# A change to a kernel

A Trainium2 kernel in raw Bass. Each change is traced through the code before it is run; then its result is given, and at the end why.

## The inputs

From the reference program:

~~~python
D_MODEL = 1024
BATCH = 1
SEQ = 1024
DEPTH = 1
D_MIX = D_MODEL
MLA_HEADS = 8
QK_NOPE = 64
QK_ROPE = 32
V_HEAD = 64
Q_LORA = 256
KV_LORA = 128
ROPE_THETA = 10000.0
Q_BLOCK = 128
SG_HEADS = 8
SG_HEAD_DIM = 64
SG_CHUNK = 128
N_EXPERTS = 32
TOP_K = 4
D_EXPERT = D_MODEL
SWIGLU_LIMIT = 7.0
SWIGLU_ALPHA = 1.702
MOE_BLOCK = 128
D_PLE = 256
EPS = 1e-6
IN_COLS = Q_LORA + KV_LORA + QK_ROPE + 2 * SG_HEADS * SG_HEAD_DIM
MLA_WIDTH = MLA_HEADS * V_HEAD
SG_WIDTH = SG_HEADS * SG_HEAD_DIM
kernel_name = "hymba_mla_sgmlp_moe_sandwich_ple"
_drawn_inputs = setup_inputs
def setup_inputs(seed: int = 0) -> dict:
    key = jax.random.key(seed)
    ks = jax.random.split(key, 32)
    f32 = jnp.float32
    def nrm(k, shape, scale):
        return jax.random.normal(k, shape, f32) * scale
    def gain(k, shape):
        return 1.0 + 0.05 * jax.random.normal(k, shape, f32)
    L = DEPTH
    return {
        "x": nrm(ks[0], (BATCH, SEQ, D_MODEL), 1.0),
        "p": nrm(ks[1], (DEPTH, BATCH, SEQ, D_PLE), 1.0),
        "positions": jnp.broadcast_to(jnp.arange(SEQ, dtype=jnp.int32), (BATCH, SEQ)),
        "attn_pre_g": gain(ks[2], (L, D_MODEL)),
        "w_in": nrm(ks[3], (L, D_MODEL, IN_COLS), D_MODEL ** -0.5),
        "q_norm_g": gain(ks[4], (L, Q_LORA)),
        "w_uq": nrm(ks[5], (L, Q_LORA, MLA_HEADS, QK_NOPE + QK_ROPE), Q_LORA ** -0.5),
        "kv_norm_g": gain(ks[6], (L, KV_LORA)),
        "w_ukv": nrm(ks[7], (L, KV_LORA, MLA_HEADS, QK_NOPE + V_HEAD), KV_LORA ** -0.5),
        "sg_norm_g": gain(ks[8], (L, SG_HEADS, SG_HEAD_DIM)),
        "w_spatial": nrm(ks[9], (L, SG_HEADS, SG_CHUNK, SG_CHUNK), SG_CHUNK ** -0.5),
        "b_spatial": 1.0 + 0.1 * jax.random.normal(ks[10], (L, SG_HEADS, SG_CHUNK), f32),
        "mla_out_g": gain(ks[11], (L, MLA_WIDTH)),
        "sg_out_g": gain(ks[12], (L, SG_WIDTH)),
        "w_out": nrm(ks[13], (L, D_MIX, D_MODEL), D_MIX ** -0.5),
        "attn_post_g": gain(ks[14], (L, D_MODEL)),
        "ffn_pre_g": gain(ks[15], (L, D_MODEL)),
        "w_router": nrm(ks[16], (L, D_MODEL, N_EXPERTS), D_MODEL ** -0.5),
        "b_router": nrm(ks[17], (L, N_EXPERTS), 0.01),
        "w_gate_up": nrm(ks[18], (L, N_EXPERTS, D_MODEL, 2 * D_EXPERT), D_MODEL ** -0.5),
        "b_gate_up": nrm(ks[19], (L, N_EXPERTS, 2 * D_EXPERT), 0.02),
        "w_down": nrm(ks[20], (L, N_EXPERTS, D_EXPERT, D_MODEL), D_EXPERT ** -0.5),
        "b_down": nrm(ks[21], (L, N_EXPERTS, D_MODEL), 0.02),
        "ffn_post_g": gain(ks[22], (L, D_MODEL)),
        "w_ple_gate": nrm(ks[23], (L, D_MODEL, D_MODEL), D_MODEL ** -0.5),
        "b_ple_gate": nrm(ks[24], (L, D_MODEL), 0.02),
        "w_ple_proj": nrm(ks[25], (L, D_PLE, D_MODEL), D_PLE ** -0.5),
        "ple_norm_g": gain(ks[26], (L, D_MODEL)),
    }
def setup_inputs(seed=0):
    import zlib
    import numpy as np
    out = dict(_drawn_inputs(seed))
    spreads = {}
    factors = {'b_gate_up': 4.318, 'b_down': 4.939, 'b_ple_gate': 8.0}
    for name, (base, spread) in spreads.items():
        noise = np.random.default_rng([zlib.crc32(name.encode()), seed]).standard_normal(out[name].shape)
        drawn = base * np.exp(spread * noise) if base else spread * noise
        out[name] = __import__('jax').numpy.asarray(drawn.astype(out[name].dtype))
    for name, factor in factors.items():
        out[name] = (out[name] * factor).astype(out[name].dtype)
    return out
~~~

## The kernel

This version passes the check below. Parts that the changes do not touch are left out, as marked.

~~~python
from contextlib import ExitStack
import numpy as np
import concourse.bass as bass
from concourse import mybir
ALU = mybir.AluOpType
ACT = mybir.ActivationFunctionType
AX = mybir.AxisListType
F32 = mybir.dt.float32
F32R = mybir.dt.float32r
I32 = mybir.dt.int32
U32 = mybir.dt.uint32
P = 128
D = 1024
SEQ = 1024
T = SEQ // P
KD = D // P
H = 8
NOPE, ROPE, VH = 64, 32, 64
HR = ROPE // 2
QK = NOPE + ROPE
QL, KVL = 256, 128
QC = QL // P
A_COLS = QL + KVL + ROPE
SGW = 512
IN_COLS = A_COLS + 2 * SGW
HC = SGW // H
E = 32
TOPK = 4
F = 1024
KF = F // P
DP = 256
KP = DP // P
# ... lines 33 to 38 stand in the diff
PI_A = 6.28125
PI_B = float(TWO_PI - PI_A)
ROUND = 1.5 * 2.0 ** 23
R_MAX = 3.1415925
CT = 320
CH = -(-CT // P)
REGION = -(-SEQ // CT) * CT
MORE = TOPK * SEQ // (CT + 1)
MAX_ITEMS = E + MORE
TAB = MAX_ITEMS + 1
WIDTHS = (128, 136, 144, 160, 176, 200, 256, 320)
EMPTY = 1 << 20
N_UNITS = 12
GU_UNITS = 8
RAW = 6
Y_BANKS = (0, 1, 4)
class Chain:
    def __init__(self, m, eng, own):
# ... lines 57 to 62 left out
class Buffers:
    def __init__(self, nc, ctx):
        def sb(name, shape, dt=F32):
            return ctx.enter_context(nc.sbuf_tensor(name, shape, dt))
        self.sem = lambda name: ctx.enter_context(nc.semaphore(name))
# ... lines 68 to 73 left out
        self.h_rows = nc.dram_tensor("h_rows", [SEQ, D], F32).ap()
        self.choice_list = nc.dram_tensor("choice_list", [E * REGION, 2], I32).ap()
        self.y_choices = nc.dram_tensor("y_choices", [SEQ * TOPK, D], F32).ap()
        self.ps = ctx.enter_context(nc.psum_tensor("ps", [P, 8, 512], F32))
        xa = sb("xa", [P, T * D])
        self.xa = xa
        self.x_sb = xa[:, :].rearrange("p (t d) -> p t d", t=T)
        self.za = xa[:, 0:T * A_COLS].rearrange("p (t c) -> p t c", t=T)
        self.qT = xa[0:QK, :].rearrange("p (h s) -> p h s", h=H)
        self.junk = sb("junk", [P, D])
        self.ident = sb("ident", [P, P])
        self.causal = sb("causal", [P, P])
        self.before = sb("before", [P, P])
        self.ones = sb("ones", [P, P])
        self.gains = sb("gains", [P, 20])
        self.stat = sb("stat", [P, 160])
        self.eps = sb("eps", [P, 1])
# ... lines 91 to 97 left out
        self.b_sp = sb("b_sp", [P, H])
# ... lines 99 to 103 left out
        self.bias_cols = sb("bias_cols", [P, 2 * KF + KD, E])
        self.bias_now = sb("bias_now", [P, 2 * KF + KD])
        self.idx_next = sb("idx_next", [P, CH, 2], I32)
        self.idx_now = sb("idx_now", [P, CH, 2], I32)
        self.mix_s = self.stat[:, 128:128 + 2 * T]
        self.g_x, self.g_q, self.g_kv = self.gains[:, 0:8], self.gains[:, 8:10], self.gains[:, 10:11]
        self.g_mix = self.gains[:, 11:19]
    def open_early(self, nc, ctx):
# ... lines 112 to 116 left out
        self.w_in = ring[:, 0:n_in].rearrange("p (k n) -> p k n", k=KD)
        self.w_uq = ring[:, n_in:n_in + 1536].rearrange("p (k n) -> p k n", k=QC)
        self.w_ukv = ring[:, 13056:14080].rearrange("p (h n) -> p h n", h=H)
# ... lines 120 to 125 left out
        self.w_spT = ring[:, 8192:9216].rearrange("p (h s) -> p h s", h=H)
        self.w_sp = ring[:, 9216:10240].rearrange("p (h s) -> p h s", h=H)
        self.sg_g = ring[:, 18176:18688]
        self.w_out = ring[:, 12288:20480].rearrange("p (k n) -> p k n", k=KD)
        self.o_sb = ring[:, 20480:24576].rearrange("p (t c) -> p t c", t=T)
# ... lines 131 to 141 left out
        self.xT = work[:, 0:8192].rearrange("p (k s) -> p k s", k=KD)
        self.kT = work[0:QK, 0:8192].rearrange("p (h s) -> p h s", h=H)
        self.mixT = work[:, 0:8192].rearrange("p (k s) -> p k s", k=KD)
        self.u_sg = work[:, 8192:12288].rearrange("p (t c) -> p t c", t=T)
        self.v_sg = work[:, 12288:16384].rearrange("p (t c) -> p t c", t=T)
    def bank(self, i, rows=P):
        return self.ps[0:rows, i, :]
def columns(vector, k):
    return vector.rearrange("l (k p) -> p (l k)", k=k)
def on_all(vector):
    return vector.rearrange("l n -> (l n)").partition_broadcast(P)
def rope(v, step, x1, x2, cos, sin, tmp, signal=None):
    step(v.tensor_tensor(tmp[0], x1, cos, ALU.mult))
    step(v.tensor_tensor(tmp[1], x2, sin, ALU.mult))
    step(v.tensor_tensor(tmp[2], x2, cos, ALU.mult))
    step(v.tensor_tensor(tmp[3], x1, sin, ALU.mult))
    step(v.tensor_tensor(x1, tmp[0], tmp[1], ALU.subtract))
    step(v.tensor_tensor(x2, tmp[2], tmp[3], ALU.add), signal)
def input_projection(nc, m, x, positions, attn_pre_g, w_in, q_norm_g, w_uq, kv_norm_g, w_ukv, sg_norm_g, b_spatial,
                     mla_out_g, sg_out_g, b_router, b_gate_up, b_down):
    with ExitStack() as ctx:
        sem = m.sem
# ... lines 164 to 170 stand in the diff
        w_in_dve = sem("w_in_dve")
        biasT_psum = sem("biasT_psum")
        biasT_copied = sem("biasT_copied")
# ... lines 174 to 180 stand in the diff
        sines = sem("sines")
        z_psum = sem("z_psum")
        z_latent = sem("z_latent")
        z_gated = sem("z_gated")
        root_latent = sem("root_latent")
        latent_ready = sem("latent_ready")
        v_root = sem("v_root")
        v_gelu_squares = sem("v_gelu_squares")
        v_squared = sem("v_squared")
        latent_squares = sem("latent_squares")
        latentT_psum = sem("latentT_psum")
        latentT_copied = sem("latentT_copied")
# ... lines 193 to 199 stand in the diff
        v_squares = m.ring[:, 18688:18688 + SGW]
        eps = m.eps[:, :]
        n_bias = 2 * KF + KD
# ... lines 203 to 216 stand in the diff
        @block.gpsimd
        def _(pool):
            g = nc.gpsimd
            step = Chain(m, pool, m.pool_step)
            pool.dma_start(m.g_x, columns(attn_pre_g, KD)).then_inc(small_loaded, 16)
            pool.dma_start(m.posi[:, :], positions.rearrange("b (t p) -> p (b t)", p=P)).then_inc(small_loaded, 16)
            pool.dma_start(m.g_q, columns(q_norm_g, QC)).then_inc(small_loaded, 16)
            pool.dma_start(m.g_kv, columns(kv_norm_g, 1)).then_inc(small_loaded, 16)
            pool.dma_start(m.g_mix[:, 0:4], columns(mla_out_g, 4)).then_inc(small_loaded, 16)
            pool.dma_start(m.g_mix[:, 4:8], columns(sg_out_g, 4)).then_inc(small_loaded, 16)
            pool.dma_start(m.b_sp[:, :], b_spatial.rearrange("l h t -> t (l h)")).then_inc(small_loaded, 16)
            pool.dma_start(m.b_r[:, :], on_all(b_router)).then_inc(small_loaded, 16)
            step(g.memset(m.eps[:, :], EPS))
            step(g.memset(m.ident[:, :], 0.0))
            step(g.affine_select(out=m.ident[:, :], in_=m.ident[:, :], compare_op=ALU.not_equal, fill=1.0, base=0,
                                 pattern=[[-1, P]], channel_multiplier=1), consts_ready)
            inv = (np.float32(1.0) / np.power(np.float32(THETA), np.arange(0, ROPE, 2, dtype=np.float32)
                                              / np.float32(ROPE))).astype(np.float32)
            for i in range(HR):
                step(g.memset(m.invf[:, i:i + 1], float(inv[i])), consts_ready)
            step(g.memset(m.causal[:, :], 0.0))
            step(g.affine_select(out=m.causal[:, :], in_=m.causal[:, :], compare_op=ALU.is_ge, fill=NEG, base=0,
                                 pattern=[[-1, P]], channel_multiplier=1))
            step(g.memset(m.ones[:, :], 1.0))
            step(g.affine_select(out=m.before[:, :], in_=m.ones[:, :], compare_op=ALU.is_gt, fill=0.0, base=0,
                                 pattern=[[1, P]], channel_multiplier=-1))
            step(g.iota(m.choice_ids[:, :, :, 0], pattern=[[P, T], [0, TOPK]], base=0, channel_multiplier=1))
            step(g.iota(m.choice_ids[:, :, :, 1], pattern=[[P * TOPK, T], [1, TOPK]], base=0,
                        channel_multiplier=TOPK))
            step(g.memset(m.idx_next[:, :, :], EMPTY))
            pool.wait_ge(small_loaded, 8 * 16)
            pool.wait_ge(w_mid_loaded, 3 * 16)
            for k in range(QC):
                step(g.tensor_scalar(m.w_uq[:, k, :], m.w_uq[:, k, :], m.g_q[:, k:k + 1], None, ALU.mult))
            step(g.tensor_scalar(m.w_ukv, m.w_ukv, m.g_kv, None, ALU.mult))
        @block.scalar
# ... lines 253 to 275 stand in the diff
                step(s.activation(m.u_sg[:, t, :], m.bank(b + 1), ACT.Gelu_apprx_tanh, scale=ms[:, t:t + 1]), z_gated)
                if t >= 1:
                    act.wait_ge(v_squared, t)
                step(s.activation(v_squares, m.v_sg[:, t, :], ACT.Square), v_gelu_squares)
                act.wait_ge(latent_squares, t + 1)
                step(s.activation(lat[:, t, 0:1], lat[:, t, 0:1], ACT.Sqrt, scale=1.0 / QL, bias=eps))
                step(s.activation(lat[:, t, 1:2], lat[:, t, 1:2], ACT.Sqrt, scale=1.0 / KVL, bias=eps), root_latent)
                act.wait_ge(v_squared, t + 1)
                step(s.activation(sgs[:, t, :], sgs[:, t, :], ACT.Sqrt, scale=1.0 / HC, bias=eps), v_root)
        @block.vector
# ... lines 286 to 298 stand in the diff
            r0, r1 = m.rtmp[0][:, :, :], m.rtmp[1][:, :, :]
            wide = [P, T, HR]
            step(v.tensor_tensor(r0, m.posf[:, :].unsqueeze(2).broadcast_to(wide),
                                 m.invf[:, :].unsqueeze(1).broadcast_to(wide), ALU.mult))
            step(v.tensor_scalar(r1, r0, float(1.0 / TWO_PI), ROUND, ALU.mult, ALU.add))
            step(v.tensor_scalar(r1, r1, ROUND, None, ALU.subtract))
# ... lines 305 to 330 stand in the diff
                for a, b, c in ((0, QL, 0), (QL, QL + KVL, 1)):
                    step(v.tensor_tensor_reduce(out=m.small_row[:, 0:b - a], in0=m.za[:, t, a:b], in1=m.za[:, t, a:b],
                                                scale=1.0, scalar=0.0, op0=ALU.mult, op1=ALU.add,
                                                accum_out=lat[:, t, c:c + 1]), latent_squares if c else None)
                rope(v, step, m.za[:, t, QL + KVL:QL + KVL + HR], m.za[:, t, QL + KVL + HR:A_COLS], m.cosb[:, t, :],
                     m.sinb[:, t, :], [r[:, t, :] for r in m.rtmp])
                dve.wait_ge(v_gelu_squares, t + 1)
                step(v.tensor_reduce(out=sgs[:, t, :], in_=v_squares.rearrange("p (h c) -> p h c", h=H), op=ALU.add,
                                     axis=AX.X), v_squared)
                dve.wait_ge(root_latent, t + 1)
                step(v.reciprocal(lat[:, t, :], lat[:, t, :]))
                step(v.tensor_scalar(m.za[:, t, 0:QL], m.za[:, t, 0:QL], lat[:, t, 0:1], None, ALU.mult))
                step(v.tensor_scalar(m.za[:, t, QL:QL + KVL], m.za[:, t, QL:QL + KVL], lat[:, t, 1:2], None,
                                     ALU.mult), latent_ready)
                dve.wait_ge(v_root, t + 1)
                step(v.reciprocal(sgs[:, t, :], sgs[:, t, :]))
                grouped = m.v_sg[:, t, :].rearrange("p (h c) -> p h c", h=H)
                step(v.tensor_tensor(grouped, grouped, sgs[:, t, :].unsqueeze(2).broadcast_to([P, H, HC]), ALU.mult))
                step(v.tensor_tensor(m.v_sg[:, t, :], m.v_sg[:, t, :], m.sg_g, ALU.mult))
                if t >= 1:
                    latentT_copy(t - 1)
            latentT_copy(T - 1)
        @block.tensor
        def _(pe):
            mm, tr = nc.tensor.matmul, nc.tensor.transpose
            pe.wait_ge(consts_ready, 1)
            def transpose_biases(i):
                pe.wait_ge(biases_loaded, 32)
                for c in range(16 * i, min(16 * i + 16, n_bias)):
# ... lines 360 to 385 stand in the diff
            for t in range(T):
# ... lines 387 to 396 stand in the diff
                                  m.w_in[:, k, a:b], start=(k == 0), stop=(k == KD - 1))
                last.then_inc(z_psum, 1)
            transpose_latents(T - 1)
def attention_operands(nc, m, w_spatial):
    with ExitStack() as ctx:
        sem = m.sem
        w_sp_loaded = sem("w_sp_loaded")
        w_spT_psum = sem("w_spT_psum")
        w_spT_copied = sem("w_spT_copied")
        w_spT_masked = sem("w_spT_masked")
        q_psum = sem("q_psum")
        q_copied = sem("q_copied")
        q_roped = sem("q_roped")
        qT_psum = sem("qT_psum")
        qT_act = sem("qT_act")
        qT_dve = sem("qT_dve")
        kv_psum = sem("kv_psum")
        kv_act = sem("kv_act")
# ... lines 415 to 418 left out
        q_row = m.ring[:, 20480:20480 + 2 * H * QK].rearrange("p (b h c) -> p b h c", b=2, h=H)
        half = H // 2
        kv_jobs = [("k", h, s) for h in range(H) for s in range(2)] + [("v", t, 0) for t in range(T)]
# ... lines 422 to 425 left out
        def _(pool):
            g = nc.gpsimd
            step = Chain(m, pool, m.pool_step)
            for h in range(H):
# ... lines 430 to 464 left out
        def _(dve):
            v = nc.vector
            step = Chain(m, dve, m.dve_step)
            for t in range(T + 1):
                if t < T:
                    dve.wait_ge(q_copied, 2 * (t + 1))
                    q = q_row[:, t % 2, :, :]
                    turn = [P, H, HR]
# ... lines 473 to 475 left out
                if t >= 1:
                    dve.wait_ge(qT_psum, t)
                    step(v.tensor_copy(m.qT[:, half:H, (t - 1) * P:t * P], m.bank(5, QK).rearrange(
# ... lines 479 to 486 left out
            for h in range(H):
# ... lines 488 to 492 left out
        def _(pe):
            mm, tr = nc.tensor.matmul, nc.tensor.transpose
            pe.wait_ge(w_sp_loaded, 16)
            for i in range(2):
                for h in range(4):
                    last = tr(m.bank(6 + i)[:, h * P:(h + 1) * P], m.w_sp[:, 4 * i + h, :], m.ident[:, :])
                last.then_inc(w_spT_psum, 1)
            for t in range(T + 1):
# ... lines 501 to 509 left out
                if t >= 1:
# ... lines 511 to 514 left out
                    for h in range(H):
                        last = tr(m.bank(4 + h // half, QK)[:, (h % half) * P:(h % half + 1) * P],
# ... lines 517 to 528 left out
                last.then_inc(kv_psum, 1)
            pe.wait_ge(w_spT_masked, 2)
            for h in range(H):
                if h >= 4:
                    pe.wait_ge(sg_gated, h - 3)
                mm(m.bank(h % 4), m.w_spT[:, h, :], m.v_sg[:, :, h * HC:(h + 1) * HC], start=True,
                   stop=True).then_inc(sg_psum, 1)
def attention(nc, m, w_out, w_out_loaded, w_out_scaled):
    with ExitStack() as ctx:
        sem = m.sem
        empty_ready = sem("empty_ready")
        cleared = sem("cleared")
        scores_psum = sem("scores_psum")
        max_ready = sem("max_ready")
        probs_ready = sem("probs_ready")
        pT_psum = sem("pT_psum")
        pT_act = sem("pT_act")
        pT_dve = sem("pT_dve")
# ... lines 547 to 553 stand in the diff
        nmax, rsum, rinv = m.stat[:, 96:100], m.stat[:, 100:104], m.stat[:, 104:108]
        def wide(n):
            return sum(i >= 4 for _, i in jobs[:n])
        @block.sync
        def _(sp):
            wo = w_out.rearrange("l (k p) n -> p (l k) n", p=P)
            for k in range(0, KD, 4):
                sp.dma_start(m.w_out[:, k:k + 4, :], wo[:, k:k + 4, :]).then_inc(w_out_loaded, 16)
            sp.wait_ge(empty_ready, 1)
            sp.dma_start(m.choice_list.rearrange("(p c) o -> p (c o)", p=P), empty).then_inc(cleared, 16)
            sp.wait_ge(cleared, 16)
        @block.gpsimd
        def _(pool):
            g = nc.gpsimd
            step = Chain(m, pool, m.pool_step)
            step(g.memset(empty, EMPTY), empty_ready)
            pool.wait_ge(w_out_loaded, 32)
            for k in range(KD):
# ... lines 572 to 574 left out
        def _(act):
            s = nc.scalar
            step = Chain(m, act, m.act_step)
            def mix_square(row, c):
                step(s.activation(squares, row, ACT.Square, accum_out=m.mix_s[:, c:c + 1]), m.mix_squares)
            for n in range(N + 1):
                if n < N:
                    w = (jobs[n][1] + 1) * P
                    act.wait_ge(max_ready, n + 1)
                    if n >= 2:
                        act.wait_ge(pT_psum, n - 1)
                    if n >= 4:
                        act.wait_ge(o_ready, n - 3)
                    step(s.activation(m.probs[:, n % 2, 0:w], m.ps[:, 2 * (n % 2):2 * (n % 2) + 2, :].rearrange(
                        "p b c -> p (b c)")[:, 0:w], ACT.Exp, bias=nmax[:, n % 4:n % 4 + 1], scale=SCALE,
                        accum_out=rsum[:, n % 4:n % 4 + 1]), probs_ready)
                if n >= 1:
                    l = n - 1
                    w = min(4, jobs[l][1] + 1) * P
                    act.wait_ge(pT_psum, l + 1)
                    if l >= 2:
                        act.wait_ge(o_psum, l - 1)
                    step(s.activation(m.probsT[:, l % 2, 0:w], m.bank(4)[:, 0:w], ACT.Copy), pT_act)
                if n % T == T // 2:
# ... lines 599 to 607 stand in the diff
            step = Chain(m, dve, m.dve_step)
            for n in range(N + 2):
                if n < N:
                    i = jobs[n][1]
                    w = (i + 1) * P
                    s = m.ps[:, 2 * (n % 2):2 * (n % 2) + 2, :].rearrange("p b c -> p (b c)")
                    dve.wait_ge(scores_psum, n + 1)
                    if n >= 4:
                        dve.wait_ge(probs_ready, n - 3)
                    step(v.tensor_tensor(s[:, w - P:w], s[:, w - P:w], m.causal[:, :], ALU.add))
                    step(v.reduce_max(nmax[:, n % 4:n % 4 + 1], s[:, 0:w], AX.X))
                    step(v.tensor_scalar(nmax[:, n % 4:n % 4 + 1], nmax[:, n % 4:n % 4 + 1], -SCALE, None, ALU.mult),
                         max_ready)
                l = n - 1
                if 0 <= l < N and jobs[l][1] >= 4:
                    w = (jobs[l][1] - 3) * P
                    dve.wait_ge(pT_psum, l + 1)
                    if l >= 2:
# ... lines 626 to 628 left out
                if l >= 0:
                    h, i = jobs[l]
                    dve.wait_ge(probs_ready, l + 1)
                    step(v.reciprocal(rinv[:, l % 4:l % 4 + 1], rsum[:, l % 4:l % 4 + 1]))
                    dve.wait_ge(o_psum, l + 1)
                    step(v.tensor_scalar(m.o_sb[:, i, h * VH:(h + 1) * VH], m.bank(6 + l % 2)[:, 0:VH],
                                         rinv[:, l % 4:l % 4 + 1], None, ALU.mult), o_ready)
        @block.tensor
        def _(pe):
            mm, tr = nc.tensor.matmul, nc.tensor.transpose
            for n in range(-1, N + 1):
                if n + 1 < N:
                    l = n + 1
                    h, i = jobs[l]
# ... lines 643 to 649 left out
                if 0 <= n < N:
                    i = jobs[n][1]
# ... lines 652 to 656 left out
                    for j in range(i + 1):
                        last = tr(m.bank(4 + j // 4)[:, (j % 4) * P:(j % 4 + 1) * P],
                                  m.probs[:, n % 2, j * P:(j + 1) * P], m.ident[:, :])
                    last.then_inc(pT_psum, 1)
                if n >= 1:
                    l = n - 1
                    h, i = jobs[l]
# ... lines 664 to 672 left out
def output_and_router(nc, m, x, w_out_scaled, attn_post_g, ffn_pre_g, w_router):
    with ExitStack() as ctx:
        sem = m.sem
# ... lines 676 to 704 left out
        eps = m.eps[:, :]
        ys, xs = m.stat[:, 16:20], m.stat[:, 20:24]
# ... lines 707 to 729 left out
        def _(sp):
# ... lines 731 to 734 left out
            for t in range(T):
                sp.dma_start(m.x_sb[:, t, :], x_t[:, t, :]).then_inc(m.x_loaded[t], 16)
# ... lines 737 to 756 left out
        def _(act):
            s = nc.scalar
            step = Chain(m, act, m.act_step)
            step(s.activation(mix_s, mix_s, ACT.Sqrt, scale=1.0 / SGW, bias=eps), mix_root)
# ... lines 761 to 766 left out
            for t in range(T):
                act.wait_ge(y_psum, t + 1)
                b = 2 + 2 * (t % 2)
                step(s.activation(m.junk[:, :], m.ps[:, b:b + 2, :].rearrange("p b c -> p (b c)"), ACT.Square,
                                  accum_out=ys[:, 0:1]))
                step(s.activation(ys[:, 1:2], ys[:, 0:1], ACT.Sqrt, scale=1.0 / D, bias=eps), y_root)
                act.wait_ge(x1_ready, t + 1)
                step(s.activation(m.junk[:, :], m.x_sb[:, t, :], ACT.Square, accum_out=xs[:, 0:1]))
                step(s.activation(xs[:, 1:2], xs[:, 0:1], ACT.Sqrt, scale=1.0 / D, bias=eps), x1_root)
# ... lines 776 to 784 left out
        def _(dve):
# ... lines 786 to 788 left out
            step(v.reciprocal(mix_s, mix_s))
            def mix_norm(t):
                step(v.tensor_scalar(m.o_sb[:, t, :], m.o_sb[:, t, :], mix_s[:, t:t + 1], None, ALU.mult))
# ... lines 792 to 804 left out
            for t in range(T):
                b = 2 + 2 * (t % 2)
                dve.wait_ge(y_root, t + 1)
                step(v.reciprocal(ys[:, 2:3], ys[:, 1:2]))
# ... lines 809 to 812 left out
                step(v.tensor_tensor(m.x_sb[:, t, :], m.x_sb[:, t, :], y, ALU.add), x1_ready)
                dve.wait_ge(x1_root, t + 1)
                step(v.reciprocal(xs[:, 2:3], xs[:, 1:2]))
                if t >= 2:
                    dve.wait_ge(h_stored[t % 2], 16 * (t // 2))
                step(v.scalar_tensor_tensor(m.h_row[:, t % 2, :], m.x_sb[:, t, :], xs[:, 2:3], m.ffn_g, ALU.mult,
# ... lines 819 to 843 left out
            step(v.reciprocal(gate_sum, gate_sum))
# ... lines 845 to 883 left out
        def _(pe):
            mm, tr = nc.tensor.matmul, nc.tensor.transpose
            def transpose_mix(t):
# ... lines 887 to 890 left out
                for k in range(KD):
                    src = m.o_sb if k < 4 else m.u_sg
                    last = tr(m.bank(k // 4)[:, (k % 4) * P:(k % 4 + 1) * P],
                              src[:, t, (k % 4) * P:(k % 4 + 1) * P], m.ident[:, :])
                last.then_inc(mixT_psum, 1)
            def transpose_h(t):
# ... lines 897 to 902 left out
                for k in range(KD):
                    last = tr(m.bank(6 + k // 4)[:, (k % 4) * P:(k % 4 + 1) * P],
# ... lines 905 to 956 left out
def experts(nc, m, late, w_gate_up, w_down, p, w_ple_gate, w_ple_proj):
    with ExitStack() as ctx:
        sem = m.sem
        def sb(name, shape, dt=F32):
            return ctx.enter_context(nc.sbuf_tensor(name, shape, dt))
        unit_loaded = [sem(f"unit_loaded{r}") for r in range(RAW)]
# ... lines 963 to 965 left out
        rows_gathered = sem("rows_gathered")
# ... lines 967 to 983 left out
        raw = [sb(f"raw{r}", [P, KD, 256]) for r in range(RAW)]
        rows = sb("rows", [P, CH, D])
# ... lines 986 to 990 left out
        yT = sb("yT", [P, 3, CT])
        y_out = sb("y_out", [P, CH, D])
        block = ctx.enter_context(nc.Block())
        def class_of(eng, i):
            return eng.value_load(m.items[0:1, bass.ds(i + TAB, 1)], min_val=0, max_val=len(WIDTHS))
        def unit_used(eng, i, u):
            if u >= GU_UNITS:
                eng.wait_ge(down_psum, i * KD + 2 * (u - GU_UNITS) + 3)
            else:
                eng.wait_ge(gate_psum if u % 2 == 0 else up_psum, i * KF + u - u % 2 + 2)
        @block.sync
        def _(sp):
            def load_unit(u, expert):
                if u < GU_UNITS:
                    src = w_gate_up.rearrange("l e (k p) n -> (l e) p k n", p=P)
                    c = (u // 2) * 256 + (u % 2) * F
                else:
                    src = w_down.rearrange("l e (k p) n -> (l e) p k n", p=P)
# ... lines 1009 to 1017 stand in the diff
                after = sp.value_load(m.items[0:1, bass.ds(i + 1, 1)], min_val=0, max_val=E - 1)
                for u in range(RAW, N_UNITS + RAW):
                    unit_used(sp, i, u - RAW)
                    load_unit(u % N_UNITS, this if u < N_UNITS else after)
            with sp.Fori(0, KD) as i:
                load_item(i)
                sp.dma_start(late.w_gate[:, bass.ds(i, 1), :], w_ple_gate.rearrange(
# ... lines 1025 to 1034 stand in the diff
            sp.sem_inc(m.mark, 1)
        @block.gpsimd
        def _(pool):
            def load_index(item):
                whole = CT // P
                first = pool.value_load(m.items[0:1, bass.ds(item + 2 * TAB, 1)], min_val=0, max_val=E * REGION - CT)
                pool.dma_start(m.idx_next[:, 0:whole, :], m.choice_list[bass.ds(first, whole * P), :].rearrange(
                    "(c p) o -> p c o", p=P)).then_inc(index_loaded, 16)
                pool.dma_start(m.idx_next[0:CT - whole * P, whole, :],
                               m.choice_list[bass.ds(first + whole * P, CT - whole * P), :]
                               ).then_inc(index_loaded, 16)
            def gather():
                for c in range(CH):
                    pool.indirect_dma_start(rows[:, c, :], None, m.h_rows,
                                            bass.IndirectOffsetOnAxis(m.idx_next[:, c, 0:1], 0),
                                            bounds_check=SEQ - 1, oob_is_err=False).then_inc(rows_gathered, 16)
            pool.wait_ge(m.list_written, 16 * T * TOPK)
            load_index(0)
            pool.wait_ge(cleared, 1)
# ... lines 1054 to 1056 left out
            with pool.Fori(0, MAX_ITEMS) as i:
                with pool.If(class_of(pool, i) > 0):
                    pool.wait_ge(rows_gathered, i * (16 * CH) + 16 * CH)
# ... lines 1060 to 1069 left out
                    for c in range(CH):
# ... lines 1071 to 1073 left out
                    pool.wait_ge(y_stored, i * (16 * CH) + 16 * CH)
                    pool.sem_inc(y_free, 1)
        @block.scalar
        def _(act):
# ... lines 1078 to 1094 left out
            with act.Fori(0, MAX_ITEMS) as i:
                cls = class_of(act, i)
                with act.If(cls > 0):
                    for n in by_width(act, cls):
                        for pair in range(KF // 2):
# ... lines 1100 to 1102 left out
                            s.activation(sig[:, :, 0:n], gate[:, :, 0:n], ACT.Sigmoid,
                                         scale=ALPHA).then_inc(sigmoid_ready, 1)
# ... lines 1105 to 1110 left out
        def _(dve):
# ... lines 1112 to 1122 left out
            with dve.Fori(0, MAX_ITEMS) as i:
                cls = class_of(dve, i)
                with dve.If(cls > 0):
                    for n in by_width(dve, cls):
                        expert = dve.value_load(m.items[0:1, bass.ds(i, 1)], min_val=0, max_val=E - 1)
                        dve.wait_ge(down_read, i * KD + 2)
                        v.tensor_copy(m.bias_now[:, :], m.bias_cols[:, :, bass.ds(expert, 1)].rearrange(
# ... lines 1130 to 1157 left out
        def _(pe):
            tr = nc.tensor.transpose
            def product(bank, u, c, x, ks, n):
                for k in ks:
                    last = nc.tensor.matmul(bank[:, 0:n], raw[u % RAW][:, k, c * P:(c + 1) * P], x[:, k, 0:n],
                                            start=(k == 0), stop=(k == KD - 1))
                return last
            def unit_here(i, u):
                pe.wait_ge(unit_loaded[u % RAW], i * (16 * N_UNITS // RAW) + 16 * (u // RAW + 1))
            def transpose_rows(k):
                for c in range(CH):
                    r = min(P, CT - c * P)
                    last = tr(m.bank(2 + k % 2)[:, c * P:c * P + r], rows[0:r, c, k * P:(k + 1) * P],
                              m.ident[0:r, 0:r])
                last.then_inc(rowsT_psum, 1)
            def transpose_out(i, e, n):
# ... lines 1174 to 1176 left out
                for c in range(-(-n // P)):
                    r = min(P, n - c * P)
                    last = tr(m.bank(Y_BANKS[c], r)[:, (e % 4) * P:(e % 4 + 1) * P], yT[:, e % 3, c * P:c * P + r],
# ... lines 1180 to 1182 left out
            pe.wait_ge(rows_gathered, 16 * CH)
# ... lines 1184 to 1189 left out
            with pe.Fori(0, MAX_ITEMS) as i:
                cls = pe.snap(class_reg)
                with pe.If(cls > 0):
                    for n in by_width(pe, cls):
# ... lines 1194 to 1214 left out
                        pe.wait_ge(rows_gathered, i * (16 * CH) + 32 * CH)
# ... lines 1216 to 1231 left out
class LateWeights:
    def __init__(self, nc, ctx, m):
        both = ctx.enter_context(nc.sbuf_tensor("late_weights", [P, KD * D + KP * D + T * DP], F32))
        self.loaded = m.sem("late_loaded")
        self.w_gate = both[:, 0:KD * D].rearrange("p (k n) -> p k n", k=KD)
        self.w_proj = both[:, KD * D:(KD + KP) * D].rearrange("p (k n) -> p k n", k=KP)
        self.p_sb = both[:, (KD + KP) * D:].rearrange("p (t d) -> p t d", t=T)
def combine_and_embed(nc, m, late, ffn_post_g, b_ple_gate, ple_norm_g, out):
    with ExitStack() as ctx:
        sem = m.sem
        def sb(name, shape):
            return ctx.enter_context(nc.sbuf_tensor(name, shape, F32))
# ... lines 1244 to 1264 left out
        post_g, gate_b, norm_g = (sb(n, [P, D]) for n in ("post_g_row", "gate_b_row", "norm_g_row"))
        inT = sb("inT", [P, 2, KD, P])
        pT = sb("pT", [P, 2, KP, P])
        y_acc = sb("y_acc", [P, 2, D])
        gate_row = sb("gate_row", [P, D])
        choices = sb("choices", [P, 2, TOPK, D])
        prod = sb("prod", [P, T, D])
        block = ctx.enter_context(nc.Block())
        eps = m.eps[:, :]
        ys, gs = m.stat[:, 0:T], m.stat[:, T:2 * T]
# ... lines 1275 to 1277 left out
        def _(sp):
# ... lines 1279 to 1289 left out
            for t in range(T):
                sp.wait_ge(out_ready, t + 1)
                sp.dma_start(out_t[:, t, :], m.x_sb[:, t, :]).then_inc(out_stored, 16)
            sp.wait_ge(out_stored, 16 * T)
        @block.gpsimd
        def _(pool):
            g = nc.gpsimd
            step = Chain(m, pool, m.pool_step)
            for t in range(T):
                pool.wait_ge(embedding_ready, t + 1)
                step(g.tensor_tensor(m.x_sb[:, t, :], m.x_sb[:, t, :], prod[:, t, :], ALU.add), out_ready)
        @block.scalar
        def _(act):
            s = nc.scalar
            step = Chain(m, act, m.act_step)
            def first_choice(t):
# ... lines 1306 to 1308 left out
                step(s.activation(y_acc[:, t % 2, :], choices[:, t % 2, 0, :], ACT.Copy,
                                  scale=m.gates[:, t, 0:1]), first_ready)
            def y_rms(t):
                act.wait_ge(y_ready, t + 1)
                step(s.activation(m.junk[:, :], y_acc[:, t % 2, :], ACT.Square, accum_out=ys[:, t:t + 1]))
                step(s.activation(ys[:, t:t + 1], ys[:, t:t + 1], ACT.Sqrt, scale=1.0 / D, bias=eps), y_root)
# ... lines 1315 to 1334 left out
            for t in range(T):
# ... lines 1336 to 1344 left out
                step(s.activation(m.junk[:, :], prod[:, t, :], ACT.Square, accum_out=gs[:, t:t + 1]))
                step(s.activation(gs[:, t:t + 1], gs[:, t:t + 1], ACT.Sqrt, scale=1.0 / D, bias=eps), gated_root)
        @block.vector
        def _(dve):
            v = nc.vector
            step = Chain(m, dve, m.dve_step)
            def combine(t):
# ... lines 1352 to 1357 left out
                step(v.reciprocal(ys[:, t:t + 1], ys[:, t:t + 1]))
                step(v.scalar_tensor_tensor(y, y, ys[:, t:t + 1], post_g[:, :], ALU.mult, ALU.mult))
                step(v.tensor_tensor(m.x_sb[:, t, :], m.x_sb[:, t, :], y, ALU.add), x2_ready)
# ... lines 1361 to 1363 left out
            def finish(t):
                g = gs[:, t:t + 1]
                dve.wait_ge(gated_root, t + 1)
                step(v.reciprocal(g, g))
# ... lines 1368 to 1385 left out
        def _(pe):
            mm, tr = nc.tensor.matmul, nc.tensor.transpose
            def transpose_p(t):
                for k in range(KP):
                    last = tr(m.bank(6 + t % 2)[:, k * P:(k + 1) * P], late.p_sb[:, t, k * P:(k + 1) * P],
                              m.ident[:, :])
                last.then_inc(pT_psum, 1)
            def transpose_x(t):
                pe.wait_ge(x2_ready, t + 1)
                if t >= 1:
                    pe.wait_ge(inT_act, t)
                    pe.wait_ge(inT_dve, t)
                for k in range(KD):
                    last = tr(m.bank(4 + k // 4)[:, (k % 4) * P:(k % 4 + 1) * P], m.x_sb[:, t, k * P:(k + 1) * P],
                              m.ident[:, :])
                last.then_inc(inT_psum, 1)
            pe.wait_ge(late.loaded, 16 * (2 * KD + 1))
            transpose_p(0)
            for t in range(T):
# ... lines 1405 to 1411 left out
                for j in range(2):
                    for k in range(KP):
                        last = mm(m.bank(2 * (t % 2) + j), pT[:, t % 2, k, :], late.w_proj[:, k, j * 512:(j + 1) * 512],
# ... lines 1415 to 1417 left out
            for t in range(T):
# ... lines 1419 to 1424 left out
                for j in range(2):
                    for k in range(KD):
                        if j == 1 and k == KD - 2 and t + 1 < T:
                            transpose_x(t + 1)
                        last = mm(m.bank(2 * (t % 2) + j), inT[:, t % 2, k, :], late.w_gate[:, k, j * 512:(j + 1) * 512],
                                  start=(k == 0), stop=(k == KD - 1))
                last.then_inc(gate_psum, 1)
def decoder_layer(nc, x, p, positions, attn_pre_g, w_in, q_norm_g, w_uq, kv_norm_g, w_ukv, sg_norm_g, w_spatial,
                  b_spatial, mla_out_g, sg_out_g, w_out, attn_post_g, ffn_pre_g, w_router, b_router, w_gate_up,
                  b_gate_up, w_down, b_down, ffn_post_g, w_ple_gate, b_ple_gate, w_ple_proj, ple_norm_g, out):
    with ExitStack() as ctx:
        ctx.enter_context(nc.allow_non_contiguous_dma(reason="vectors of 1024 elements as columns"))
        m = Buffers(nc, ctx)
        with ExitStack() as early:
            m.open_early(nc, early)
            input_projection(nc, m, x, positions, attn_pre_g, w_in, q_norm_g, w_uq, kv_norm_g, w_ukv, sg_norm_g,
# ... lines 1441 to 1445 left out
        late = LateWeights(nc, ctx, m)
        experts(nc, m, late, w_gate_up, w_down, p, w_ple_gate, w_ple_proj)
        combine_and_embed(nc, m, late, ffn_post_g, b_ple_gate, ple_norm_g, out)
_INS = ["x", "p", "positions", "attn_pre_g", "w_in", "q_norm_g", "w_uq", "kv_norm_g", "w_ukv", "sg_norm_g",
        "w_spatial", "b_spatial", "mla_out_g", "sg_out_g", "w_out", "attn_post_g", "ffn_pre_g", "w_router",
        "b_router", "w_gate_up", "b_gate_up", "w_down", "b_down", "ffn_post_g", "w_ple_gate", "b_ple_gate",
        "w_ple_proj", "ple_norm_g"]
def kernel(**inputs):
# ... lines 1454 to 1461 left out
    out = nc.dram_tensor("out", (1, SEQ, D), F32, kind="ExternalOutput").ap()
# ... lines 1463 to 1465 left out
~~~

## The check

Each version is built for the chip and then run in the instruction-level simulator with its race detector on. The run must end, and the outputs must be finite and agree with the reference within bounds. A version can fail by a data race, a semaphore race, a deadlock, NaN or inf, wrong values, a read of memory that it has not written, or a refusal by the build. The simulator fills memory that was never written with NaN and refuses most reads of bytes that still belong to an earlier tile. The race detector takes semaphore waits and drains, with what follows from them, as order. Queue order serves between TensorE's matmuls and transposes, except in the row-tile case below; on another engine it does not order a compute instruction's write after an earlier compute instruction's read, whatever the distance. It also counts as data races, when nothing orders them, two engines on one PSUM bank and 32-partition quadrant, reads included; two matmuls from different row tiles of one tiling mode into one bank and quadrant; and two Pool instructions in which different Q7 cores both read or both write the same 16 partitions, the cores being counted from each operand's start partition. A wait on an engine's compute instruction covers its earlier compute instructions. Most reads of SBUF or PSUM bytes last written under another tensor's name are refused, padding included.

## Change 1, to the kernel above

~~~diff
--- before.py
+++ after.py
@@ -33,6 +33,7 @@
 EPS = 1e-6
 SCALE = float(QK) ** -0.5
 LIMIT, ALPHA = 7.0, 1.702
+TILE_ORDER = (0, 2, 4, 6, 7, 5, 3, 1)
 THETA = 10000.0
 NEG = -3.0e38
 TWO_PI = 2 * np.pi
@@ -164,7 +165,7 @@
         x_loaded = m.x_loaded
         biases_loaded = sem("biases_loaded")
         small_loaded = sem("small_loaded")
-        w_in_loaded = sem("w_in_loaded")
+        w_in_loaded = [sem(f"w_in_loaded{k}") for k in range(KD // 2)]
         w_mid_loaded = sem("w_mid_loaded")
         consts_ready = sem("consts_ready")
         w_in_act = sem("w_in_act")
@@ -174,7 +175,6 @@
         xT_psum = sem("xT_psum")
         xT_act = sem("xT_act")
         xT_dve = sem("xT_dve")
-        squares_x = sem("squares_x")
         root_x = sem("root_x")
         rstd_x = sem("rstd_x")
         angles = sem("angles")
@@ -193,7 +193,6 @@
         block = ctx.enter_context(nc.Block())
         bgu_rows = m.work[0:E, 8192:8192 + 2 * F]
         bd_rows = m.work[0:E, 8192 + 2 * F:8192 + 2 * F + D]
-        ssx = m.stat[:, 0:T]
         ms = m.stat[:, T:2 * T]
         lat = m.stat[:, 2 * T:4 * T].rearrange("p (t c) -> p t c", t=T)
         sgs = m.stat[:, 32:32 + T * H].rearrange("p (t h) -> p t h", t=T)
@@ -203,14 +202,14 @@
         @block.sync
         def _(sp):
             x_t = x.rearrange("b (t p) d -> p (b t) d", p=P)
+            wi = w_in.rearrange("l (k p) n -> p (l k) n", p=P)
             for t in range(T):
                 sp.dma_start(m.x_sb[:, t, :], x_t[:, t, :]).then_inc(x_loaded[t], 16)
                 if t == 1:
                     sp.dma_start(bgu_rows, b_gate_up.rearrange("l e n -> (l e) n")).then_inc(biases_loaded, 16)
                     sp.dma_start(bd_rows, b_down.rearrange("l e n -> (l e) n")).then_inc(biases_loaded, 16)
-            wi = w_in.rearrange("l (k p) n -> p (l k) n", p=P)
-            for k in range(0, KD, 2):
-                sp.dma_start(m.w_in[:, k:k + 2, :], wi[:, k:k + 2, :]).then_inc(w_in_loaded, 16)
+                    for k in range(0, KD, 2):
+                        sp.dma_start(m.w_in[:, k:k + 2, :], wi[:, k:k + 2, :]).then_inc(w_in_loaded[k // 2], 16)
             sp.dma_start(m.sg_g, on_all(sg_norm_g.rearrange("l h c -> l (h c)"))).then_inc(w_mid_loaded, 16)
             sp.dma_start(m.w_uq, w_uq.rearrange("l (k p) h c -> p (l k) (h c)", p=P)).then_inc(w_mid_loaded, 16)
             sp.dma_start(m.w_ukv, w_ukv.rearrange("l p h c -> (l p) h c")).then_inc(w_mid_loaded, 16)
@@ -253,23 +252,27 @@
         def _(act):
             s = nc.scalar
             step = Chain(m, act, m.act_step)
-            for t in range(T):
+            def prepare_x(t):
                 act.wait_ge(x_loaded[t], 16)
-                step(s.activation(m.junk[:, :], m.x_sb[:, t, :], ACT.Square, accum_out=ssx[:, t:t + 1]), squares_x)
+                step(s.activation(m.junk[:, :], m.x_sb[:, t, :], ACT.Square, accum_out=ms[:, t:t + 1]))
+                step(s.activation(ms[:, t:t + 1], ms[:, t:t + 1], ACT.Sqrt, scale=1.0 / D, bias=eps), root_x)
                 act.wait_ge(xT_psum, t + 1)
-                step(s.activation(m.xT[:, 0:4, t * P:(t + 1) * P], m.bank(2 * (t % 2)).rearrange(
+                step(s.activation(m.xT[:, 0:4, t * P:(t + 1) * P], m.bank(6).rearrange(
                     "p (k s) -> p k s", k=4), ACT.Copy), xT_act)
+            act.wait_ge(consts_ready, 1)
+            prepare_x(0)
             act.wait_ge(small_loaded, 8 * 16)
-            act.wait_ge(w_in_loaded, 4 * 16)
             for k in range(1, KD, 2):
+                act.wait_ge(w_in_loaded[k // 2], 16)
                 step(s.activation(m.w_in[:, k, :], m.w_in[:, k, :], ACT.Copy, scale=m.g_x[:, k:k + 1]), w_in_act)
-            step(s.activation(ms, ssx, ACT.Sqrt, scale=1.0 / D, bias=eps), root_x)
             act.wait_ge(angles, 1)
             step(s.activation(m.sinb[:, :, :], m.rtmp[0][:, :, :], ACT.Sin))
             step(s.activation(m.cosb[:, :, :], m.rtmp[0][:, :, :], ACT.Sin, scale=0.5), sines)
-            act.wait_ge(rstd_x, 1)
             act.wait_ge(biasT_psum, 2)
             for t in range(T):
+                if t + 1 < T:
+                    prepare_x(t + 1)
+                act.wait_ge(rstd_x, t + 1)
                 act.wait_ge(z_psum, t + 1)
                 b = 3 * (t % 2)
                 step(s.activation(m.v_sg[:, t, :], m.bank(b + 2), ACT.Gelu_apprx_tanh, scale=ms[:, t:t + 1]), z_gated)
@@ -286,13 +289,21 @@
         def _(dve):
             v = nc.vector
             step = Chain(m, dve, m.dve_step)
-            for t in range(T):
+            def prepare_x(t):
+                dve.wait_ge(root_x, t + 1)
+                step(v.reciprocal(ms[:, t:t + 1], ms[:, t:t + 1]), rstd_x)
                 dve.wait_ge(xT_psum, t + 1)
-                step(v.tensor_copy(m.xT[:, 4:8, t * P:(t + 1) * P], m.bank(2 * (t % 2) + 1).rearrange(
+                step(v.tensor_copy(m.xT[:, 4:8, t * P:(t + 1) * P], m.bank(7).rearrange(
                     "p (k s) -> p k s", k=4)), xT_dve)
+            prepare_x(0)
+            for i in range(2):
+                dve.wait_ge(biasT_psum, i + 1)
+                n = min(16, n_bias - 16 * i)
+                step(v.tensor_copy(m.bias_cols[:, 16 * i:16 * i + n, :], m.bank(6 + i)[:, 0:n * E].rearrange(
+                    "p (c e) -> p c e", e=E)), biasT_copied)
             dve.wait_ge(small_loaded, 8 * 16)
-            dve.wait_ge(w_in_loaded, 4 * 16)
             for k in range(0, KD, 2):
+                dve.wait_ge(w_in_loaded[k // 2], 16)
                 step(v.tensor_scalar(m.w_in[:, k, :], m.w_in[:, k, :], m.g_x[:, k:k + 1], None, ALU.mult), w_in_dve)
             dve.wait_ge(consts_ready, 1 + HR)
             step(v.tensor_copy(m.posf[:, :], m.posi[:, :]))
@@ -305,26 +316,20 @@
             step(v.scalar_tensor_tensor(r0, r1, -PI_A, r0, ALU.mult, ALU.add))
             step(v.scalar_tensor_tensor(r0, r1, -PI_B, r0, ALU.mult, ALU.add))
             step(v.tensor_scalar(r0, r0, R_MAX, -R_MAX, ALU.min, ALU.max), angles)
-            dve.wait_ge(root_x, 1)
-            step(v.reciprocal(ms, ms), rstd_x)
-            for i in range(2):
-                dve.wait_ge(biasT_psum, i + 1)
-                n = min(16, n_bias - 16 * i)
-                step(v.tensor_copy(m.bias_cols[:, 16 * i:16 * i + n, :], m.bank(6 + i)[:, 0:n * E].rearrange(
-                    "p (c e) -> p c e", e=E)), biasT_copied)
             dve.wait_ge(sines, 1)
             step(v.tensor_tensor(m.cosb[:, :, :], m.cosb[:, :, :], m.cosb[:, :, :], ALU.mult))
             step(v.tensor_scalar(m.cosb[:, :, :], m.cosb[:, :, :], -2.0, 1.0, ALU.mult, ALU.add))
-            dve.wait_ge(rstd_x, 1)
             dve.wait_ge(w_mid_loaded, 3 * 16)
             def latentT_copy(t):
                 dve.wait_ge(latentT_psum, t + 1)
                 tok = slice(t * P, (t + 1) * P)
-                b = m.bank(6 + t % 2)
+                b = m.bank(6)
                 step(v.tensor_copy(m.cqT[:, :, tok], b[:, 0:QL].rearrange("p (k s) -> p k s", k=QC)))
                 step(v.tensor_copy(m.ckvT[:, tok], b[:, QL:QL + P]))
                 step(v.tensor_copy(m.krT[NOPE:QK, tok], b[NOPE:QK, QL + P:QL + 2 * P]), latentT_copied)
             for t in range(T):
+                if t + 1 < T:
+                    prepare_x(t + 1)
                 dve.wait_ge(z_psum, t + 1)
                 step(v.tensor_scalar(m.za[:, t, :], m.bank(3 * (t % 2))[:, 0:A_COLS], ms[:, t:t + 1], None, ALU.mult),
                      z_latent)
@@ -360,26 +365,27 @@
                     last = tr(m.bank(6 + i)[:, (c - 16 * i) * E:(c - 16 * i + 1) * E],
                               m.work[0:E, 8192 + c * P:8192 + (c + 1) * P], m.ident[0:E, 0:E])
                 last.then_inc(biasT_psum, 1)
-            for t in range(T):
+            def transpose_x(t):
                 pe.wait_ge(x_loaded[t], 16)
-                if t >= 2:
-                    pe.wait_ge(xT_act, t - 1)
-                    pe.wait_ge(xT_dve, t - 1)
+                if t == 1:
+                    pe.wait_ge(biasT_copied, 2)
+                if t >= 3:
+                    pe.wait_ge(latentT_copied, t - 2)
                 for k in range(KD):
-                    last = tr(m.bank(2 * (t % 2) + k // 4)[:, (k % 4) * P:(k % 4 + 1) * P],
+                    last = tr(m.bank(6 + k // 4)[:, (k % 4) * P:(k % 4 + 1) * P],
                               m.x_sb[:, t, k * P:(k + 1) * P], m.ident[:, :])
                 last.then_inc(xT_psum, 1)
+            transpose_x(0)
+            pe.wait_ge(xT_act, 1)
+            pe.wait_ge(xT_dve, 1)
             for i in range(2):
                 transpose_biases(i)
-            pe.wait_ge(xT_act, T)
-            pe.wait_ge(xT_dve, T)
             def transpose_latents(t):
                 pe.wait_ge(latent_ready, t + 1)
-                if t < 2:
-                    pe.wait_ge(biasT_copied, t + 1)
-                else:
-                    pe.wait_ge(latentT_copied, t - 1)
-                b = m.bank(6 + t % 2)
+                pe.wait_ge(xT_act, min(t + 3, T))
+                if t >= 1:
+                    pe.wait_ge(latentT_copied, t)
+                b = m.bank(6)
                 for i in range(3):
                     tr(b[:, i * P:(i + 1) * P], m.za[:, t, i * P:(i + 1) * P], m.ident[:, :])
                 tr(b[0:QK, 3 * P:4 * P], m.za[:, t, A_COLS - QK:A_COLS], m.ident[:, :]).then_inc(latentT_psum, 1)
@@ -387,10 +393,14 @@
                 if t >= 2:
                     pe.wait_ge(z_latent, t - 1)
                     pe.wait_ge(z_gated, 2 * (t - 1))
+                pe.wait_ge(xT_act, t + 1)
+                pe.wait_ge(xT_dve, t + 1)
                 for k in range(KD):
                     if t == 0:
                         pe.wait_ge(w_in_act if k % 2 else w_in_dve, k // 2 + 1)
-                    if t >= 1 and k == KD - 2:
+                    if k == KD // 2 and t + 1 < T:
+                        transpose_x(t + 1)
+                    if t >= 1 and k == KD - 1:
                         transpose_latents(t - 1)
                     for j, (a, b) in enumerate(((0, A_COLS), (A_COLS, A_COLS + SGW), (A_COLS + SGW, IN_COLS))):
                         last = mm(m.bank(3 * (t % 2) + j)[:, 0:b - a], m.xT[:, k, t * P:(t + 1) * P],
@@ -547,7 +557,7 @@
         o_psum = sem("o_psum")
         o_ready = sem("o_ready")
         block = ctx.enter_context(nc.Block())
-        jobs = [(h, i) for h in range(H) for i in range(T)]
+        jobs = [(h, i) for h in range(H) for i in TILE_ORDER]
         N = len(jobs)
         empty = m.junk[:, 0:E * REGION * 2 // P].bitcast(I32)
         squares = m.scr[:, 2560:3072]
@@ -599,9 +609,9 @@
                     mix_square(m.u_sg[:, n // T, :], T + n // T)
                 if n - 2 >= N - T:
                     act.wait_ge(o_ready, n - 1)
-                    mix_square(m.o_sb[:, (n - 2) % T, :], (n - 2) % T)
+                    mix_square(m.o_sb[:, jobs[n - 2][1], :], jobs[n - 2][1])
             act.wait_ge(o_ready, N)
-            mix_square(m.o_sb[:, T - 1, :], T - 1)
+            mix_square(m.o_sb[:, jobs[N - 1][1], :], jobs[N - 1][1])
         @block.vector
         def _(dve):
             v = nc.vector
@@ -1009,9 +1019,8 @@
                     c = (u - GU_UNITS) * 256
                 src = src[bass.ds(expert, 1), :, :, c:c + 256].rearrange("e p k n -> (e p) k n")
                 sp.dma_start(raw[u % RAW][:, :, :], src).then_inc(unit_loaded[u % RAW], 16)
+            sp.wait_ge(rows_gathered, 16 * CH)
             for u in range(RAW):
-                if u == RAW // 2:
-                    sp.wait_ge(rows_gathered, 16 * CH)
                 load_unit(u, 0)
             def load_item(i):
                 this = sp.value_load(m.items[0:1, bass.ds(i, 1)], min_val=0, max_val=E - 1)
@@ -1025,10 +1034,10 @@
                     "l (k p) n -> p (l k) n", p=P)[:, bass.ds(i, 1), :]).then_inc(late.loaded, 16)
                 sp.dma_start(late.p_sb[:, bass.ds(i, 1), :], p.rearrange(
                     "l b (t p) d -> p (l b t) d", p=P)[:, bass.ds(i, 1), :]).then_inc(late.loaded, 16)
+            sp.dma_start(late.w_proj, w_ple_proj.rearrange("l (k p) n -> p (l k) n", p=P)).then_inc(late.loaded, 16)
             with sp.Fori(KD, MAX_ITEMS) as i:
                 with sp.If(class_of(sp, i) > 0):
                     load_item(i)
-            sp.dma_start(late.w_proj, w_ple_proj.rearrange("l (k p) n -> p (l k) n", p=P)).then_inc(late.loaded, 16)
             n_items = sp.value_load(m.items[0:1, 3 * TAB:3 * TAB + 1], min_val=E, max_val=MAX_ITEMS)
             for r in range(RAW):
                 sp.wait_ge(unit_loaded[r], n_items * (16 * N_UNITS // RAW) + 16)
~~~

### Trace

1. The hunks, in order.
- `TILE_ORDER` is a new constant, a permutation of 0..7.
- `w_in_loaded` becomes four semaphores. `squares_x` and `ssx` go, and row sums now use `ms`, which is `stat[:, 8:16]`.
- SP: the w_in DMAs move behind x tile 1.
- ACT: `prepare_x(t)` does Square, Sqrt and a copy out of bank 6. Tile 0 comes first, then t+1 inside the z loop.
- DVE: `prepare_x(t)` does reciprocal and a copy out of bank 7. The bias copies move up, and latents use bank 6 only.
- PE: x(0) first, then biases, then x(t+1) at k=4 and latents(t-1) at k=7.
- Attention: `jobs` uses `TILE_ORDER`, and the mix squares index through `jobs`.
- Experts: SP waits for `rows_gathered` before unit 0, and the `w_proj` load moves before the second loop.

2. Does a signalled step still chain on its own engine? The removed `dve.wait_ge(rstd_x, 1)` makes this matter, and the body of `Chain` is left out. The passing code writes `m.za[:, t, :]` in a step carrying `z_latent`, and the next DVE instruction, `tensor_tensor_reduce`, reads it with no other wait. VectorE does not make that safe by itself, as the Trainium skill says in "VectorE: DVE Perf Modes", so the step must wait after a signal too. Hence Square, Sqrt on `ms[:, t:t+1]` and later DVE uses of the reciprocal are ordered.

3. `eps` and `ident`. The first Sqrt now runs early. `act.wait_ge(consts_ready, 1)` precedes it, and the first increment is on the ident `affine_select`, chained after the eps memset. PE waits for the same value. Both bytes are written.

4. w_in. The DMA of rows k:k+2 increments `w_in_loaded[k // 2]`. ACT takes k=1,3,5,7 with indices 0..3, and DVE takes 0,2,4,6 with indices 0..3, each after `small_loaded` 128 for g_x. PE waits for k//2+1 on the matching engine at t=0. One DMA per semaphore leaves no partial-count issue.

5. PE start. x(0) writes banks 6 and 7, `xT_psum`=1. ACT reads 6, DVE reads 7. PE waits `xT_act` 1 and `xT_dve` 1, then biases(0) goes to bank 6 and biases(1) to bank 7. The bias transposes have 32 rows and the x ones 128, so queue order might not serve between them. Between x(0) and biases lie the two waits; between biases and x(1) lies `pe.wait_ge(biasT_copied, 2)`. DVE may read bank 6 while PE writes bank 7: different banks.

6. PE z(0): `xT_act` and `xT_dve` are at 1. At k=4 it waits `w_in_dve` 3, then x(1), `xT_psum`=2. z groups sit in banks 0-2, so transposes into 6 and 7 clear no bits of an open group. z(1): waits 2 and 2, at k=4 x(2) overwrites 6 and 7, whose readers of x(1) are covered by those waits. At k=7 latents(0) waits `latent_ready` 1 and `xT_act` 3, so ACT has read x(2) from bank 6. DVE may still read bank 7, a different bank.

7. Middle trip, z(4): start waits `z_latent` 3, `z_gated` 6, `xT_act` 5, `xT_dve` 5. At k=4 x(5) waits `latentT_copied` 3, which covers latents(2), issued in z(3). At k=7 latents(3) waits `latent_ready` 4, `xT_act` 6 and `latentT_copied` 3. Last trip, z(7): no x; latents(6) waits `xT_act` min(9,8)=8 and `latentT_copied` 6. After the loop latents(7) waits 8, 8 and 7. Every bank-6 overwrite has its reader behind a wait.

8. Is there a cycle? ACT before the loop needs `xT_psum` 1, w_in, `angles` and `biasT_psum` 2. DVE gives `angles` after bias copies and its w_in rows, none of which need `sines`. PE reaches `biasT_psum` 2 from `xT_act` 1 and `xT_dve` 1. ACT t=0 then waits `xT_psum` 2, which needs `w_in_act` 2, `w_in_dve` 3 and `biasT_copied` 2, all given earlier. DVE t=0 waits `root_x` 2 from ACT `prepare_x(1)`, reached after `sines`. No cycle there.

9. In the middle, PE z(t) at k=4 waits `latentT_copied` t-1. For t=2 that is 1, given by `latentT_copy(0)` at the end of DVE t=1. That trip needs `z_psum` 2, `root_latent` 2 and `v_root` 2; ACT t=1 gives those after `z_psum` 2 and `xT_psum` 3, all already issued. Then ACT t=2 waits `xT_psum` 4, released at once. At t=7, latents(6) need count 6, from the copy at the end of DVE t=6. The final wait for 7 comes from DVE t=7, needing `z_psum` 8. The chain advances to the end.

10. The overlap of `za` with `x_sb` is the serious one, because x tiles are still pending while za is written. `za[:, t]` covers floats 416t to 416t+416 and x tile t starts at 1024t. za[0] lies in tile 0, za[2] (832..1248) in tiles 0 and 1, za[4] (1664..2080) in 1 and 2, za[7] (2912..3328) in 2 and 3. No za[t] passes tile t. DVE writes za[t] after `z_psum` t+1; PE's x(t) transposes precede that, and z(t) began behind `xT_act` t+1, which follows the Square reading tile t. So both readers and, through `x_loaded`, the DMA are ordered.

11. Other SBUF. xT columns are per t and z(t) waits both halves. Bias rows lie in `u_sg`'s range; ACT writes `u_sg` after `biasT_psum` 2. `junk` now gets Squares during the loop. Printed DVE scratch there is `small_row` and `rtmp`, whose definitions are left out, so an alias to `junk` cannot be seen; `junk` itself is its own printed tensor. ACT uses `ms[:, t]` as scale after `rstd_x` t+1. The z banks are split: DVE b, ACT b+1 and b+2.

12. Attention. `wide(n)` counts i>=4 over the actual prefix, so any order keeps the count right. First jobs i=0,2,4: widths 128, 384, 640; bank 5 is copied for i=4 only, behind `pT_psum` l+1. The `nmax` and `probs` guards go by n, not i. PE's own waits on `pT_act` and `pT_dve` are left out. Mix squares: n=58 handles job 56, row 0, after `o_ready` 57; n=64 handles job 62, row 3; then job 63, row 1, after 64. All eight rows once, in the last head, so each row is complete.

13. Experts. Could the earlier wait close a cycle? Pool's printed `load_index(0)` and `cleared` wait name no unit load, and PE's first wait is also `pe.wait_ge(rows_gathered, 16 * CH)`, so units 0-2 had no consumer before it. The code raising `cleared` is left out. Pool's next gather is behind a wait for 48, so the value cannot be mixed. `w_proj` goes to its own slice of `late_weights`, and the reader waits for 16*(2*KD+1)=272, the unchanged total.

14. Weighing. No printed line gives a fault. The riskiest new access is DVE's write of za over x tiles during streaming, closed by `pe.wait_ge(xT_act, t + 1)` before z(t) together with `z_psum`. Second is bank 6 shared by x and latents, closed by `xT_act` min(t+3, T) and `latentT_copied`. What remains is aliasing in left-out lines. The forecast is a pass.

Verdict before the run: it passes the check (chance of passing: 87 in 100).

### Result

The version passed the check.

## Why change 1 passed

A near version failed with a data race:

~~~text
PsumBankConflict: PSUM bank conflict (core 0): Activation READ(ps) and the earlier PE WRITE(ps) both use PSUM bank 6, partitions 0-31, and nothing orders them: the earlier instruction is PE instruction #94 and engine Activation is only synchronized with PE instructions through #84.
Prior Instruction I-916 :  PE Matmult wait:S[xT_act]>=2 out=[dt.float32@ps_set+3072:[[4096, 128], [1, 128]]] in=[dt.float32@ident_set:[[128, 128], [1, 128]], dt.float32@xa_set:[[8192, 128], [1, 128]]] start_tensor_calc=True stop_tensor_calc=True is_transpose=True tile_size=(128, 128) tile_position=(0, 0) 
[cut]
~~~

From that version to this one:

~~~diff
--- before.py
+++ after.py
@@ -383,5 +383,7 @@
             def transpose_latents(t):
                 pe.wait_ge(latent_ready, t + 1)
-                pe.wait_ge(xT_act, min(t + 2, T))
+                pe.wait_ge(xT_act, min(t + 3, T))
+                if t >= 1:
+                    pe.wait_ge(latentT_copied, t)
                 b = m.bank(6)
                 for i in range(3):
~~~

The easiest place to break is PSUM bank 6, which the x transposes and the latent transposes now share. In `z(1)`, PE issues `transpose_x(2)` at `k == KD // 2`, then `transpose_latents(0)` at `k == KD - 1`. ACT copies x tile 2 out of `m.bank(6)` and only then brings `xT_act` to 3. The line `pe.wait_ge(xT_act, min(t + 3, T))` makes latents(0) wait for that 3.

The near version had `min(t + 2, T)`. Its message shows a PE transpose with `wait:S[xT_act]>=2`, output `ps_set+3072` (6 × 512, bank 6) and input at the start of `xa_set`, which fits za tile 0. That is latents(0). The Activation read is likely the tile 2 copy.

The second added line, `pe.wait_ge(latentT_copied, t)`, matters at the end. For t from 1 to 5 the preceding `transpose_x(t + 2)` already waits for that count. Before latents(6) and latents(7) no such transpose stands, and `latent_ready` is raised before `latentT_copy(t - 1)` in the same DVE trip. Removing that line alone was not run.

The deciding rule is that two engines on one bank and quadrant need an order. The message states it, and the skill page on PSUM makes it a hardware error.

The trace in hindsight. The forecast was right. Steps 6 and 7 decided it: latents(0) behind `xT_act` 3, latents(3) behind `xT_act` 6 and `latentT_copied` 3, and latents(6) and latents(7) behind counts 6 and 7. Step 2 inferred the left-out body of `Chain` from the passing code, step 11 left open whether DVE scratch aliases `junk`, step 12 left PE's waits on `pT_act` and `pT_dve` unseen, and step 13 left the code raising `cleared` unseen. The pass shows that none of these failed in the simulator; it settles nothing about the chip.

To carry over. When one PSUM bank comes to serve two interleaved uses of the same columns, list its writes in PE issue order and check that each waits for the reader of the write just before it, with the last trips checked separately, where one use has stopped and its waits no longer cover the other.
